# A change to a kernel

A Trainium2 kernel in Tile. Each change is traced through the code before it is run; then its result is given, and at the end why.

## The inputs

From the reference program:

~~~python
D_MODEL = 1024
BATCH = 1
SEQ = 256
DEPTH = 2
GRID_W = 64
CTX_LEN = 256
BLOCK = 128
WINDOW = 128
ROPE_THETA = 10000.0
A_HQ = 8
A_HKV = 2
A_HD = 64
B_H = 4
B_HD = 64
B_VD = 2 * B_HD
C_HQ = 8
C_HKV = 2
C_HD = 128
N_EXPERTS = 16
N_GROUPS = 4
EXPERTS_PER_GROUP = N_EXPERTS // N_GROUPS
TOP_K = 2
D_EXPERT = 512
N_EVEN = (DEPTH + 1) // 2
N_ODD = DEPTH // 2
ALPHA = (2 * DEPTH) ** 0.25
BETA = (8 * DEPTH) ** -0.25
LN_EPS = 1e-5
QK_EPS = 1e-6
SUBLN_EPS = 1e-5
EVEN_SPLITS = (A_HQ * A_HD, A_HKV * A_HD, A_HKV * A_HD, B_H * 2 * B_HD, B_H * 2 * B_HD, B_H * B_VD)
EVEN_IN = sum(EVEN_SPLITS)
EVEN_OUT = A_HQ * A_HD + B_H * B_VD
ODD_SPLITS = (C_HQ * C_HD, C_HKV * C_HD, C_HKV * C_HD)
ODD_IN = sum(ODD_SPLITS)
ODD_OUT = C_HQ * C_HD
kernel_name = 'hybrid_diffusion_window_diff_axial_moe'
_drawn_inputs = setup_inputs
def setup_inputs(seed: int = 0) -> dict:
    key = jax.random.key(seed)
    ks = jax.random.split(key, 25)
    def nrm(k, shape, s):
        return jax.random.normal(k, shape, jnp.float32) * s
    return {
        'x': nrm(ks[0], (BATCH, SEQ, D_MODEL), 1.0),
        'c': nrm(ks[1], (BATCH, D_MODEL), 1.0),
        'ctx': nrm(ks[2], (BATCH, CTX_LEN, D_MODEL), 1.0),
        'c_ctx': nrm(ks[3], (D_MODEL,), 1.0),
        'w_mod': nrm(ks[4], (DEPTH, D_MODEL, 6 * D_MODEL), 0.5 * D_MODEL ** -0.5),
        'b_mod': nrm(ks[5], (DEPTH, 6 * D_MODEL), 0.02),
        'ln_g': 1.0 + nrm(ks[6], (DEPTH, 2, D_MODEL), 0.02),
        'ln_b': nrm(ks[7], (DEPTH, 2, D_MODEL), 0.02),
        'w_in_even': nrm(ks[8], (N_EVEN, D_MODEL, EVEN_IN), D_MODEL ** -0.5),
        'w_out_even': nrm(ks[9], (N_EVEN, EVEN_OUT, D_MODEL), BETA * EVEN_OUT ** -0.5),
        'sink_logits': nrm(ks[10], (N_EVEN, A_HQ), 0.5),
        'lam_q1': nrm(ks[11], (N_EVEN, B_HD), 0.1),
        'lam_k1': nrm(ks[12], (N_EVEN, B_HD), 0.1),
        'lam_q2': nrm(ks[13], (N_EVEN, B_HD), 0.1),
        'lam_k2': nrm(ks[14], (N_EVEN, B_HD), 0.1),
        'subln_g': 1.0 + nrm(ks[15], (N_EVEN, B_VD), 0.02),
        'w_in_odd': nrm(ks[16], (N_ODD, D_MODEL, ODD_IN), D_MODEL ** -0.5),
        'w_out_odd': nrm(ks[17], (N_ODD, ODD_OUT, D_MODEL), BETA * ODD_OUT ** -0.5),
        'q_norm_g': 1.0 + nrm(ks[18], (N_ODD, C_HD), 0.02),
        'k_norm_g': 1.0 + nrm(ks[19], (N_ODD, C_HD), 0.02),
        'w_router': nrm(ks[20], (D_MODEL, N_EXPERTS), D_MODEL ** -0.5),
        'b_router': nrm(ks[21], (N_EXPERTS,), 0.01),
        'w_gate': nrm(ks[22], (DEPTH, N_EXPERTS, D_MODEL, D_EXPERT), D_MODEL ** -0.5),
        'w_up': nrm(ks[23], (DEPTH, N_EXPERTS, D_MODEL, D_EXPERT), D_MODEL ** -0.5),
        'w_down': nrm(ks[24], (DEPTH, N_EXPERTS, D_EXPERT, D_MODEL), BETA * D_EXPERT ** -0.5),
    }
def setup_inputs(seed=0):
    import zlib
    import numpy as np
    out = dict(_drawn_inputs(seed))
    spreads = {}
    factors = {'b_mod': 3.574,
     'sink_logits': 200.0,
     'lam_q1': 5.094,
     'lam_k1': 8.0,
     'lam_q2': 8.0,
     'lam_k2': 8.0,
     'subln_g': 27.693,
     'q_norm_g': 76.123,
     'k_norm_g': 79.739,
     'b_router': 3.593}
    for name, (base, spread) in spreads.items():
        noise = np.random.default_rng([zlib.crc32(name.encode()), seed]).standard_normal(out[name].shape)
        drawn = base * np.exp(spread * noise) if base else spread * noise
        out[name] = jnp.asarray(drawn.astype(out[name].dtype))
    for name, factor in factors.items():
        out[name] = (out[name] * factor).astype(out[name].dtype)
    return out
~~~

## The kernel

This version passes the check below. Parts that the changes do not touch are left out, as marked.

~~~python
import math
import numpy as np
import concourse.bass as bass
import concourse.tile as tile
from concourse import mybir
from concourse.masks import make_identity
F32 = mybir.dt.float32
F32R = mybir.dt.float32r
BF = mybir.dt.bfloat16
I32 = mybir.dt.int32
AF = mybir.ActivationFunctionType
ALU = mybir.AluOpType
AX = mybir.AxisListType
PSUM = bass.MemoryType.PSUM
# ... lines 15 to 17 left out
P = 128
D = 1024
NE = 16
ALPHA = 4.0 ** 0.25
LAM0 = 0.2
BIG = 1.0e6
# ... lines 24 to 37 stand in the diff
def cut(cap):
    out, r = [], 0
    while r < cap:
        n = 128 if cap - r >= 128 else (64 if cap - r >= 64 else 32)
        out.append((r, n))
        r += n
    return out
def const_layout():
    parts, off, start = {}, 0, []
    def add(name, a):
        nonlocal off
        a = np.ascontiguousarray(np.asarray(a, np.float32).reshape(P, -1))
        parts[name] = (len(start) - 1, off - start[-1], a)
        off += a.shape[1]
    def rope_tables(nm, hd):
# ... lines 53 to 57 left out
        cr, sr, cc, sc = np.cos(ar), np.sin(ar), np.cos(ac), np.sin(ac)
# ... lines 59 to 72 left out
    add("i4", np.broadcast_to(4.0 - np.arange(4), (P, 4)))
    add("i16", np.broadcast_to(16.0 - np.arange(16), (P, 16)))
    tk = np.zeros((P, 4, 4))
    tk[:, :, 0] = np.arange(P)[:, None]
# ... lines 77 to 82 stand in the diff
        add(f"dcap{l}", np.broadcast_to(np.array(c["dyn"] + (0,) * (ndyn(l) - len(c["dyn"]))), (P, ndyn(l))))
        nj, jj = [], []
        p = np.arange(P)
        for r0, R in blocks_of(l):
# ... lines 87 to 101 left out
class K:
# ... lines 103 to 109 left out
    def wdma(self, *pairs):
        for dst, src in pairs:
            i = self.nc.sync.dma_start(dst, src)
            if self.last_w is not None:
                self.tc.add_manual_dep(i.ins, self.last_w, NOSYNC, reason="weight order")
# ... lines 115 to 123 left out
        return pool.tile(shape, F32, name=tag, tag=tag, bufs=n)
    def wload(self, src, K, n):
        kk = 2048 // n
        ts = []
# ... lines 128 to 132 left out
    def psum(self, shape, role="acc", dt=F32):
        tag, bufs = self.pmap[role]
        return self.pp.tile(shape, dt, name=tag, tag=tag, bufs=bufs)
    def phase(self, kind):
        if self.c_pp:
            self.c_pp()
        g = self.tc.tile_pool(name=f"pp{self.npp}", bufs=1, space=PSUM)
        self.npp += 1
        self.pp = g.__enter__()
        self.c_pp = lambda: g.__exit__(None, None, None)
# ... lines 143 to 149 stand in the diff
        if len(shape) == 2:
            v = v.rearrange("p (a b) -> p a b", b=shape[1])
        return v
# ... lines 153 to 156 left out
    def tr(self, out, in_, n=128):
        self.nc.tensor.transpose(out, in_, self.ident[:n, :n])
    def rows(self, dst, col, n):
        nc = self.nc
        ps = self.psum([8 * n, P], "tr")
        self.tr(ps, col.rearrange("p a k -> p (a k)"))
        r = self.wk0.tile([8 * n, P], F32, name="cr", tag="cr", bufs=2)
        nc.vector.tensor_copy(r, ps)
        self.ndr += 1
        d = self.dp.tile([8 * n, P], F32, name=f"rows{self.ndr}")
# ... lines 167 to 176 stand in the diff
        r = self.wk0.tile([n, P], F32, name="cr", tag="cr", bufs=2)
        self.load(r, src_rows)
        ps = self.psum([P, n], "tr")
        self.tr(ps, r, n)
        nc.vector.tensor_copy(dst, ps)
    def load(self, dst, src):
        self.nc.sync.dma_start(dst, src)
    def wload1(self, dst, src):
# ... lines 185 to 204 left out
        ps = self.psum([P, 16], "tr")
# ... lines 206 to 221 left out
        for dst, nm in ((self.lng, "ln_g"), (self.lnb, "ln_b")):
# ... lines 223 to 227 left out
        self.load(self.brow16, bass.AP(tensor=a["b_router"].tensor, offset=0, ap=[[0, P], [1, NE]]))
    def rstd(self, out, var, n, eps):
        t = self.sm.tile([P, n], F32, name="ve", tag="ve")
        self.nc.vector.tensor_scalar(t, var, float(eps), None, op0=ALU.add)
        self.nc.gpsimd.tensor_tensor(out, t, self.nhalf[:, :n], op=ALU.pow)
    def mod_load(self, l, r):
        src = self.a["w_mod"][l].rearrange("(k p) n -> p k n", p=P)
# ... lines 235 to 237 left out
        acc = self.wk0.tile([P, 512], F32, name="macc", tag="macc")
# ... lines 239 to 253 left out
        pt = self.psum([P, 4, P], "m")
# ... lines 255 to 277 left out
        nc.vector.scalar_tensor_tensor(s, sc, 1.0, g, op0=ALU.add, op1=ALU.mult)
        nc.vector.scalar_tensor_tensor(b, sc, 1.0, bb, op0=ALU.add, op1=ALU.mult)
        nc.vector.tensor_add(b, b, sh)
    def split(self, hi, lo, src):
        self.nc.scalar.copy(hi, src)
        self.nc.vector.tensor_sub(lo, src, hi)
    def mm3(self, ps, xh, xl, wh, wl, first, last):
        mm = self.nc.tensor.matmul
        mm(ps, xh, wh, start=first, stop=False)
        mm(ps, xh, wl, start=False, stop=False)
        mm(ps, xl, wh, start=False, stop=last)
# ... lines 289 to 321 left out
        kk = 2
        ts = []
# ... lines 324 to 331 left out
        ps = self.psum([P, n], "acc")
# ... lines 333 to 336 left out
        ps = self.psum([P, n], "acc")
# ... lines 338 to 344 left out
        ov = out.rearrange("p (h d) -> p h d", d=hd)
        zv = z.rearrange("p (h d) -> p h d", d=hd)
        cb = c[:, None, :].to_broadcast([P, nh, hd])
        nc.vector.tensor_tensor(ov, zv, cb, op=ALU.mult)
# ... lines 349 to 356 left out
        src = self.a["w_in_even"][0].rearrange("(k p) n -> p k n", p=P)
# ... lines 358 to 361 left out
        ts = []
# ... lines 363 to 398 left out
        self.load(self.sink, bass.AP(tensor=a["sink_logits"].tensor, offset=0, ap=[[0, P], [1, 8]]))
        self.lq = ap.tile([P, 4, 64], F32, name="lq")
        for i, nm in enumerate(("lam_q1", "lam_k1", "lam_q2", "lam_k2")):
# ... lines 402 to 410 left out
        nc.vector.tensor_copy(self.mk[:, 1], self.const("m1"))
# ... lines 412 to 420 left out
    def attn_a(self, part, g, qk, v, oT):
        nc, wk, sm = self.nc, self.wk, self.sm
        mk = self.mk
        k0, nk = (0, 512) if part == 0 else (256, 256)
        nkt = nk // P
        for i in range(2):
            pr = 2 * g + i
            nsk = self.nsk[:, 2 * pr:2 * pr + 2]
            for tt in range(2):
                t = 2 * part + tt
                pss = []
                st = sm.tile([P, 5, 2], F32, name="st", tag="st")
# ... lines 433 to 453 left out
                PT = []
# ... lines 455 to 469 left out
        nc, wk, sm = self.nc, self.wk, self.sm
        k0, nk = (0, 512) if part == 0 else (256, 256)
        nkt = nk // P
        st = sm.tile([P, 2, 8], F32, name="stb", tag="stb")
# ... lines 474 to 495 left out
            aT = wk.tile([P, nkt, P], F32, name="aT", tag="PT", bufs=4)
# ... lines 497 to 507 left out
        pt = self.psum([P, 2, P], "tr")
# ... lines 509 to 517 left out
        for i, nm in enumerate(("q_norm_g", "k_norm_g")):
# ... lines 519 to 531 left out
    def odd(self, get_h, oT, pre):
        nc, a = self.nc, self.a
        ap, wk, sm = self.ap, self.wk, self.sm
# ... lines 535 to 581 left out
        for h in range(8):
            kv = h // 4
            PT = wk.tile([P, 4, 256], F32, name="PT", tag="big", bufs=2)
# ... lines 585 to 602 left out
    def norm(self, z, act=False):
        nc, sm = self.nc, self.sm
        bs = sm.tile([P, 2, 6], F32, name="bs", tag="bs")
        for h in range(2):
            nc.vector.bn_stats(bs[:, h], z[:, 512 * h:512 * h + 512])
        mv = sm.tile([P, 4], F32, name="mv", tag="mv")
        nc.vector.bn_aggr(mv[:, 0:2], bs)
        self.rstd(mv[:, 2:3], mv[:, 1:2], 1, 1e-5)
        if act:
            nc.vector.scalar_tensor_tensor(mv[:, 3:4], mv[:, 0:1], -1.0, mv[:, 2:3], op0=ALU.mult, op1=ALU.mult)
            nc.scalar.activation(z, z, AF.Identity, scale=mv[:, 2:3], bias=mv[:, 3:4])
        else:
            nc.vector.tensor_scalar(z, z, mv[:, 0:1], mv[:, 2:3], op0=ALU.subtract, op1=ALU.mult)
    def out_load(self, l):
        src = (self.a["w_out_even"], self.a["w_out_odd"])[l][0]
        return self.wload(src.rearrange("(k p) n -> p k n", p=P), 8, D)
    def out_proj(self, l, ts, w, oT, rows, h2d, score):
        nc, wk = self.nc, self.wkb
        for t in ts:
# ... lines 622 to 634 left out
            for hh in range(2):
                pt = self.psum([P, 4, P], "tr")
# ... lines 637 to 647 left out
            sc = score[:, t, :]
            nc.scalar.activation(sc, ps, AF.Exp, scale=-1.0)
            nc.vector.tensor_scalar(sc, sc, 1.0, None, op0=ALU.add)
            nc.vector.reciprocal(sc, sc)
# ... lines 652 to 658 stand in the diff
            self.nc.vector.tensor_copy(G[:, 3 * c], self.mvec(l, c, 2))
            self.affine(G[:, 3 * c + 1], G[:, 3 * c + 2], self.lng[:, 2 * l], self.lnb[:, 2 * l],
                        self.mvec(l, c, 4), self.mvec(l, c, 3))
# ... lines 662 to 673 left out
    def route_a(self, l, T, s, rp):
        nc, sm = self.nc, self.sm
        V = nc.vector
# ... lines 677 to 686 stand in the diff
        sv = sel.rearrange("p t (g i) -> p (t g) i", i=4)
        p6 = t_("p6", G, 6)
        TT(p6[:, :, 0:3], sv[:, :, 0:1].to_broadcast([P, G, 3]), sv[:, :, 1:4], op=ALU.add)
# ... lines 690 to 693 left out
        m1 = t_("m1", T, 1)
# ... lines 695 to 710 left out
        TT(A, o[0], o[1], op=ALU.add)
        Ab = t_("Ab", T, NE, dt=BF)
        V.tensor_copy(Ab, A)
        pr = self.psum([P, T, NE], "ix")
        for t in range(T):
            for u in range(t + 1):
                nc.tensor.matmul(pr[:, t, :], self.onesb if u < t else self.trib, Ab[:, u, :], start=u == 0, stop=u == t)
# ... lines 718 to 747 stand in the diff
        V.tensor_reduce(pos, gt, axis=AX.X, op=ALU.add)
        iota = self.const("iota")
        PM = t_("PM", ND, ND)
        TT(PM, pos[:, None, :].to_broadcast([P, ND, ND]), iota[:, 0:ND][:, :, None].to_broadcast([P, ND, ND]), op=ALU.is_equal)
# ... lines 752 to 805 stand in the diff
            for r0, R in cut(cap):
                dd = self.sp.tile([P, T, P], BF, name="dd", tag="dd")
                nj = P // R
                nc.vector.tensor_tensor(dd.rearrange("p t (j r) -> p t j r", r=R),
                                        iota[:, r0:r0 + R][:, None, None, :].to_broadcast([P, T, nj, R]),
                                        rt["Rs"][:, :, sc:sc + 1][:, :, :, None].to_broadcast([P, T, nj, R]), op=ALU.is_equal)
# ... lines 812 to 819 stand in the diff
        c = self.sm.tile([P, n, 4], F32, name="ixc", tag="ixc", bufs=2)
        nc.vector.tensor_copy(c, pi)
        nc.vector.tensor_add(w[:, 0], c[:, :, 0], c[:, :, 1])
        nc.vector.tensor_scalar(w[:, 1], c[:, :, 3], -8192.0, 8192.0, op0=ALU.mult, op1=ALU.add)
        nc.vector.tensor_add(w[:, 0], w[:, 0], w[:, 1])
        nc.vector.tensor_copy(gi, w[:, 0])
        nc.vector.tensor_add(w[:, 2], w[:, 0], c[:, :, 2])
        if nj is not None:
            nc.vector.tensor_tensor(w[:, 2], w[:, 2], nj, op=ALU.mult)
            nc.vector.tensor_tensor(w[:, 2], w[:, 2], jj, op=ALU.add)
        nc.vector.tensor_copy(si, w[:, 2])
    def expert_load(self, l, kind, i):
# ... lines 832 to 835 left out
        for nm in ("w_gate", "w_up", "w_down"):
            K = 4 if nm == "w_down" else 8
            if kind == "s":
                src = a[nm][l][CAPS[l]["first"] + i].rearrange("(k p) f -> p k f", p=P)
# ... lines 840 to 843 left out
    def gather(self, xg, gi, R, h2d, NT):
        self.nc.gpsimd.indirect_dma_start(out=xg[:R, :], out_offset=None, in_=h2d[:, :], in_offset=IOA(ap=gi[:R, :], axis=0),
                                          bounds_check=NT - 1, oob_is_err=False)
    def scatter(self, y, si, R, yd, NT):
        nj = P // R
        self.nc.gpsimd.indirect_dma_start(out=yd.rearrange("r (j w) -> (r j) w", j=nj), out_offset=IOA(ap=si, axis=0),
                                          in_=y, in_offset=None, bounds_check=2 * NT * nj - 1, oob_is_err=False)
    def xgT(self, xg, R):
        nc = self.nc
        xt = self.ep.tile([P, 8, R], F32, name="xt", tag="xt")
        kb = min(8, 512 // R)
        for k0 in range(0, 8, kb):
            pt = self.psum([P, kb, R], "tr")
            for k in range(kb):
                self.tr(pt[:, k, :], xg[:R, P * (k0 + k):P * (k0 + k) + P], R)
            nc.any.tensor_copy(xt[:, k0:k0 + kb, :], pt)
        return xt
    def hidden(self, xt, R, gate, up):
        nc, ep = self.nc, self.ep
        aT = ep.tile([P, 4, R], F32, name="aT", tag="aT")
# ... lines 864 to 878 left out
        W = 8 * R
        q = 512 // W
        ps = self.psum([P, W])
        for k in range(8):
            for j in range(2 * q):
                src = gate(k) if j < q else up(k)
                jj = j % q
                nc.tensor.matmul(ps[R * j:R * j + R, :], xt[:, k, :], src[:, W * jj:W * jj + W],
                                 start=k == 0, stop=k == 7, tile_position=(0, R * j), skip_group_check=True)
        gu = ep.tile([P, W], F32, name="gu", tag="gu")
        nc.any.tensor_copy(gu, ps)
        n = W // P
        pt = self.psum([P, n, 2, q, R], "tr")
        for i in range(n):
            self.tr(pt[:, i].rearrange("p a b c -> p (a b c)"), gu[:, P * i:P * i + P])
        sg = ep.tile([P, n, q, R], F32, name="sgs", tag="sg")
        nc.scalar.activation(sg, pt[:, :, 0], AF.Sigmoid)
# ... lines 896 to 948 stand in the diff
        rt = self.rt
        ro = self.gp.tile([P, NE, T, T], F32, name=f"ro{l}")
        fl = self.gp.tile([P, NE, T], F32, name=f"fl{l}")
        for b in range(T):
            for t in range(T):
                nc.vector.scalar_tensor_tensor(ro[:, :, b, t], rt["rk"][:, t, :], -128.0 * b, rt["cap"], op0=ALU.add, op1=ALU.subtract)
            nc.vector.tensor_scalar(fl[:, :, b], rt["ov"], -128.0 * b, None, op0=ALU.add)
        fi = self.gp.tile([P, NE, T], I32, name=f"fi{l}")
# ... lines 957 to 963 stand in the diff
        NT = P * T
        v = nc.values_load(self.ovi[0:1, 0:1], min_val=0, max_val=512)
        ro, fi, k2 = prep
        rod, fid, k2d = self.rod[l], self.fid[l], self.k2d[l]
        tok = self.const("tok", 4, 4)
        iota = self.const("iota")
        with tc.If(v > 0):
# ... lines 971 to 973 left out
            with tc.For_i(0, NE, 1) as e, tc.tile_pool(name=f"ov{l}", bufs=2) as vp:
                fl = vp.tile([1, T], I32, name="fl")
                nc.sync.dma_start(fl, fid[bass.ds(e, 1)])
                for b in range(T):
                    fv = nc.values_load(fl[0:1, b:b + 1], min_val=0, max_val=512)
                    with tc.If(fv > 0):
                        rs = vp.tile([P, T, T], F32, name="rs")
# ... lines 981 to 1022 stand in the diff
        for k in range(2):
            self.nc.scalar.dma_start(y[:, k], yd[k * NT + P * t:k * NT + P * t + P, :])
        return y
    def combine(self, t, y, rg2):
        nc = self.nc
        nc.scalar.activation(y[:, 0], y[:, 0], AF.Copy, scale=self.gate[:, t, 0:1])
        nc.vector.scalar_tensor_tensor(y[:, 1], y[:, 1], self.gate[:, t, 1:2], y[:, 0], op0=ALU.mult, op1=ALU.add)
        nc.vector.tensor_mul(y[:, 1], y[:, 1], rg2[:, t // 2])
        nc.vector.tensor_add(self.xs[:, t, :], self.xs[:, t, :], y[:, 1])
        self.norm(self.xs[:, t, :], True)
    def scale_rows(self, T, r, alpha):
# ... lines 1034 to 1041 stand in the diff
            if u < 2:
                self.attn_a(part, u, *unit[u], oT)
            else:
# ... lines 1045 to 1064 left out
    def run(self):
        tc, nc, a = self.tc, self.nc, self.a
        def pool(name, bufs=1, side="left", **kw):
            g = tc.tile_pool(name=name, bufs=bufs, side=side, **kw)
            return g.__enter__(), lambda: g.__exit__(None, None, None)
        self.cp, c_cp = pool("cp")
        self.sm, c_sm = pool("sm", 4)
        self.wk0, c_wk0 = pool("wk0", 1)
        ring, c_ring = pool("ring")
        self.ring_add(ring, RING)
        self.gp, c_gp = pool("gp")
# ... lines 1076 to 1083 stand in the diff
        xsp, c_xs = pool("xs", side="right")
        self.xs = xsp.tile([P, 4, D], F32, name="xs")
        self.setup()
        c_fp = None
        for l in range(2):
            T = 4 if l == 0 else 2
            NT = P * T
            self.score = self.gp.tile([P, T, NE], F32, name=f"score{l}")
# ... lines 1092 to 1109 left out
            if l == 0:
# ... lines 1111 to 1120 left out
                oT = op.tile([P, 8, 512], F32, name="oT", tag="xo")
                w = self.even(h, oT, c_h, right)
                ts = (0, 1, 2, 3)
            else:
                self.phase("attn")
                s1, b1 = self.in_cols(1, False)
# ... lines 1127 to 1133 stand in the diff
                def get_h(t):
                    return self.tile_hT(self.xs[:, t, :], t, s1, b1)
                self.odd(get_h, oT, pre)
# ... lines 1137 to 1142 left out
                ts = (0, 1)
            if l == 0:
                c_wk()
# ... lines 1146 to 1152 stand in the diff
            if c_fp:
                c_fp()
            ring3, c_ring3 = pool(f"ring3{l}") if RING3[l] else (None, lambda: None)
            if RING3[l]:
# ... lines 1157 to 1194 stand in the diff
        c_wk()
        c_fp()
        c_xs()
# ... lines 1198 to 1202 left out
_OUT = (1, 256, 1024)
def build(tc, *args):
    K(tc, dict(zip(_INS + ["cst", "out"], args))).run()
def kernel(**inputs):
# ... lines 1207 to 1210 left out
    for name in _INS + ["cst"]:
        a = CONST if name == "cst" else np.ascontiguousarray(inputs[name])
        arrays[f"in_{name}_dram"] = a
        args.append(nc.dram_tensor(f"in_{name}_dram", a.shape, mybir.dt.from_np(a.dtype), kind="ExternalInput").ap())
    args.append(nc.dram_tensor("out_0_dram", _OUT, F32, kind="ExternalOutput").ap())
# ... lines 1216 to 1219 left out
~~~

## The check

Each version is built for the chip and then run in the instruction-level simulator with its race detector on. The run must end, and the outputs must be finite and agree with the reference within bounds. A version can fail by a data race, a semaphore race, a deadlock, NaN or inf, wrong values, a read of memory that it has not written, or a refusal by the build. The simulator fills memory that was never written with NaN and refuses most reads of bytes that still belong to an earlier tile. Tile gives a tile its slot at its first write; tiles of one tag take their slots in the order in which the code first writes them, while other ready work may be reordered; a deadlock over slots is found when the kernel is built.

## Change 1, to the kernel above

~~~diff
--- before.py
+++ after.py
@@ -24,14 +24,14 @@
 NEG = -1.0e30
 RING = 6
 RING2 = 6
-RING3 = (1, 2)
+RING3 = (1, 0)
 CAPS = (
     {"first": 13, "static": (128, 32, 64),
      "dyn": (256, 160, 160, 128, 96, 64, 64, 32, 32, 32, 32, 32, 32),
      "order": (1, 6, 0, 7, 2, 8, 3, 9, 4, 10, 5, 11, 12)},
-    {"first": 0, "static": (64, 192),
-     "dyn": (128, 96, 64, 64, 32, 32, 32, 32, 32, 32, 32),
-     "order": (0, 4, 1, 5, 2, 6, 3, 7, 8, 9, 10)},
+    {"first": 11, "static": (32, 32, 32),
+     "dyn": (192, 128, 96, 64, 64, 64, 32, 32, 32, 32),
+     "order": (6, 0, 7, 1, 8, 2, 3, 4, 5, 9)},
 )
 def ndyn(l):
     return NE - len(CAPS[l]["static"])
@@ -77,6 +77,9 @@
     tk[:, :, 1] = 128.0 * np.arange(4)[None, :]
     tk[:, :, 3] = 1.0
     add("tok", tk)
+    p = np.arange(P)
+    for R in (128, 64, 32):
+        add(f"jm{R}", p[:, None] // R == np.arange(P // R)[None, :])
     for l in range(2):
         c = CAPS[l]
         add(f"scap{l}", np.broadcast_to(np.array(c["static"]), (P, NE - ndyn(l))))
@@ -143,7 +146,8 @@
         if kind == "attn":
             self.pmap = {"s": ("s", 2), "tr": ("tr", 2), "o": ("o", 1), "acc": ("acc", 2), "m": ("m", 1)}
         else:
-            self.pmap = {"acc": ("acc", 4), "tr": ("tr", 3), "ix": ("ix", 1)}
+            self.pmap = {"acc": ("acc", 4), "tr": ("tr", 3), "ix": ("ix", 1)} if kind == "moe0" else \
+                {"acc": ("acc", 3), "tr": ("tr", 2), "ix": ("ix", 1), "c": ("c", 2)}
     def const(self, name, *shape):
         part, o, n = CL[name]
         v = self.cst[part][:, o:o + n]
@@ -167,10 +171,22 @@
         nc.scalar.dma_start(d, r)
         self.load(dst.rearrange("p a d -> p (a d)"),
                   d.rearrange("a b -> (a b)")[None, :].to_broadcast([P, n * D]))
-    def ln_rows(self, l, i, pool, nm, chain=False):
-        r = pool.tile([P, 2, D], F32, name=nm)
+    def rows_cut(self, dst, col):
+        nc = self.nc
+        ps = self.psum([8, P], "tr")
+        self.tr(ps, col.rearrange("p a k -> p (a k)"))
+        r = self.wk0.tile([8, P], F32, name="cr", tag="cr", bufs=2)
+        nc.vector.tensor_copy(r, ps)
+        d = self.dp.tile([1, D], F32, name="rowc")
+        nc.scalar.dma_start(d.rearrange("o (k p) -> (o k) p", p=P), r)
+        for R, v in dst.items():
+            W = D * R // P
+            for j in range(P // R):
+                self.load(v[R * j:R * j + R, :], d[:, W * j:W * j + W].to_broadcast([R, W]))
+    def ln_rows(self, l, i, pool, nm, tags=None):
+        r = [pool.tile([P, D], F32, name=f"{nm}{j}", tag=(tags or (nm + "0", nm + "1"))[j]) for j in range(2)]
         for j, src in enumerate(("ln_g", "ln_b")):
-            (self.wload1 if chain else self.load)(r[:, j], bass.AP(tensor=self.a[src].tensor, offset=(2 * l + i) * D, ap=[[0, P], [1, D]]))
+            (self.wload1 if tags else self.load)(r[j], bass.AP(tensor=self.a[src].tensor, offset=(2 * l + i) * D, ap=[[0, P], [1, D]]))
         return r
     def cols(self, dst, src_rows, n):
         nc = self.nc
@@ -652,7 +668,10 @@
             h2 = wk.tile([P, D], F32, name="h2", tag="h2")
             nc.vector.tensor_mul(h2, self.xs[:, t, :], G2)
             nc.vector.tensor_add(h2, h2, B2)
-            nc.scalar.dma_start(h2d[P * t:P * t + P, :], h2)
+            if l == 0:
+                nc.scalar.dma_start(h2d[P * t:P * t + P, :], h2)
+            else:
+                self.split(self.h2s[0][:, t], self.h2s[1][:, t], h2)
     def mid_rows(self, l, n, pool):
         G = self.wk0.tile([P, 3 * n, 8], F32, name="G", tag="Gc")
         for c in range(n):
@@ -677,10 +696,10 @@
         TT = V.tensor_tensor
         def t_(name, *shape, dt=F32):
             return rp.tile([P] + list(shape), dt, name=name)
-        RH = t_("RH", T, NE, 4, dt=BF)
+        RH = t_("RH", T, NE, 4 + l, dt=BF)
         tok = self.const("tok", 4, 4)
         for t in range(T):
-            V.tensor_copy(RH[:, t], tok[:, t][:, None, :].to_broadcast([P, NE, 4]))
+            V.tensor_copy(RH[:, t, :, 0:4], tok[:, t][:, None, :].to_broadcast([P, NE, 4]))
         sel = t_("sel", T, NE)
         TT(sel, s, self.brow16[:, None, :].to_broadcast([P, T, NE]), op=ALU.add)
         G = 4 * T
@@ -718,30 +737,73 @@
         V.tensor_scalar(A, A, -BIG, BIG, op0=ALU.mult, op1=ALU.add)
         rk = t_("rk", T, NE)
         TT(rk, pr, A, op=ALU.add)
+        NS = NE - ndyn(l)
+        st = CAPS[l]["first"]
+        Rs = t_("Rs", T, NE)
+        V.tensor_copy(Rs[:, :, 0:NS], rk[:, :, st:st + NS])
+        if l == 0:
+            V.tensor_scalar(RH[:, :, 0:NS, 2], o[1][:, :, st:st + NS], float(P * T), None, op0=ALU.mult)
+        self.rt = dict(Rs=Rs, RH=RH, rk=rk, o=o, Ab=Ab, s=s)
+    def pieces(self, dst, src, tmp):
+        V = self.nc.vector
+        V.tensor_copy(dst(0), src)
+        V.tensor_tensor(tmp, src, dst(0), op=ALU.subtract)
+        V.tensor_copy(dst(1), tmp)
+        V.tensor_tensor(tmp, tmp, dst(1), op=ALU.subtract)
+        V.tensor_copy(dst(2), tmp)
+    def gates(self, l, T, rp):
+        V = self.nc.vector
+        TT = V.tensor_tensor
+        o, s = self.rt["o"], self.rt["s"]
+        def t_(name, *shape, dt=F32):
+            return rp.tile([P] + list(shape), dt, name=name)
+        g = t_("g", T, 2)
+        m1 = t_("m1c", T, 1)
+        tmp = t_("tmp", T, NE)
+        for i in range(2):
+            TT(tmp, o[i], s, op=ALU.mult)
+            V.tensor_reduce(g[:, :, i], tmp, axis=AX.X, op=ALU.add)
+        V.tensor_reduce(m1[:, :, 0], g, axis=AX.X, op=ALU.add)
+        V.reciprocal(m1, m1)
+        gate = self.gp.tile([P, T, 2], F32, name=f"gate{l}")
+        TT(gate, g, m1.to_broadcast([P, T, 2]), op=ALU.mult)
+        if l == 0:
+            self.gate = gate
+            return
+        gE = t_("gE", T, NE)
+        TT(gE, o[0], gate[:, :, 0:1].to_broadcast([P, T, NE]), op=ALU.mult)
+        TT(tmp, o[1], gate[:, :, 1:2].to_broadcast([P, T, NE]), op=ALU.mult)
+        TT(gE, gE, tmp, op=ALU.add)
+        self.rt["gE"] = gE
+        NS = NE - ndyn(l)
+        st = CAPS[l]["first"]
+        RH = self.rt["RH"]
+        self.pieces(lambda i: RH[:, :, 0:NS, 2 + i], gE[:, :, st:st + NS], tmp[:, :, 0:NS])
+    def route_b(self, l, T, rp):
+        nc = self.nc
+        V = nc.vector
+        TT = V.tensor_tensor
+        Rs, RH, rk, o, Ab = [self.rt[k] for k in ("Rs", "RH", "rk", "o", "Ab")]
         ND, NS = ndyn(l), NE - ndyn(l)
         st = CAPS[l]["first"]
-        d0 = NS if st == 0 else 0
-        Rs = t_("Rs", T, NE)
-        V.tensor_copy(Rs[:, :, 0:NS], rk[:, :, st:st + NS])
-        V.tensor_scalar(RH[:, :, 0:NS, 2], o[1][:, :, st:st + NS], float(P * T), None, op0=ALU.mult)
-        self.rt = dict(Rs=Rs, RH=RH, rk=rk, o=o, Ab=Ab, s=s)
-    def route_b(self, l, T, rp):
-        nc = self.nc
-        V = nc.vector
-        TT = V.tensor_tensor
-        Rs, RH, rk, o, Ab, s = [self.rt[k] for k in ("Rs", "RH", "rk", "o", "Ab", "s")]
-        ND, NS = ndyn(l), NE - ndyn(l)
-        st = CAPS[l]["first"]
-        d0 = NS if st == 0 else 0
         def t_(name, *shape, dt=F32):
             return rp.tile([P] + list(shape), dt, name=name)
+        def others(name, v):
+            if st == 0:
+                return v[:, :, NS:NE]
+            if st + NS == NE:
+                return v[:, :, 0:st]
+            c = t_(name, v.shape[1], ND)
+            V.tensor_copy(c[:, :, 0:st], v[:, :, 0:st])
+            V.tensor_copy(c[:, :, st:ND], v[:, :, st + NS:NE])
+            return c
         pc = self.psum([P, NE], "ix")
         for t in range(T):
             nc.tensor.matmul(pc, self.onesb, Ab[:, t, :], start=t == 0, stop=t == T - 1)
-        cnt = t_("cnt", NE)
-        V.tensor_copy(cnt, pc)
+        cnt = t_("cnt", 1, NE)
+        V.tensor_copy(cnt[:, 0], pc)
         key = t_("key", ND)
-        V.scalar_tensor_tensor(key, cnt[:, d0:d0 + ND], 16.0, self.const("i16")[:, 0:ND], op0=ALU.mult, op1=ALU.add)
+        V.scalar_tensor_tensor(key, others("cntD", cnt)[:, 0], 16.0, self.const("i16")[:, 0:ND], op0=ALU.mult, op1=ALU.add)
         gt = t_("gt", ND, ND)
         TT(gt, key[:, None, :].to_broadcast([P, ND, ND]), key[:, :, None].to_broadcast([P, ND, ND]), op=ALU.is_gt)
         pos = t_("pos", ND)
@@ -752,54 +814,53 @@
         TT(gt, PM, iota[:, 0:ND][:, None, :].to_broadcast([P, ND, ND]), op=ALU.mult)
         idf = t_("idf", ND)
         V.tensor_reduce(idf, gt, axis=AX.X, op=ALU.add)
+        V.tensor_scalar(key, idf, float(st), float(NS), op0=ALU.is_ge, op1=ALU.mult)
         self.ids = self.gp.tile([P, ND], I32, name=f"ids{l}")
-        V.tensor_scalar(self.ids, idf, float(d0), None, op0=ALU.add)
+        TT(self.ids, idf, key, op=ALU.add)
+        second = others("secD", o[1] if l == 0 else self.rt["gE"])
+        rkD = others("rkD", rk)
         K2 = t_("K2", T, ND)
         big = t_("big", ND, ND)
         for t in range(T):
-            for dst, srcv in ((Rs[:, :, NS:NE], rk), (K2, o[1])):
-                TT(big, PM, srcv[:, t, d0:d0 + ND][:, None, :].to_broadcast([P, ND, ND]), op=ALU.mult)
+            for dst, srcv in ((Rs[:, :, NS:NE], rkD), (K2, second)):
+                TT(big, PM, srcv[:, t][:, None, :].to_broadcast([P, ND, ND]), op=ALU.mult)
                 V.tensor_reduce(dst[:, t], big, axis=AX.X, op=ALU.add)
-        V.tensor_scalar(RH[:, :, NS:NE, 2], K2, float(P * T), None, op0=ALU.mult)
+        if l == 0:
+            V.tensor_scalar(RH[:, :, NS:NE, 2], K2, float(P * T), None, op0=ALU.mult)
+        else:
+            self.pieces(lambda i: RH[:, :, NS:NE, 2 + i], K2, big[:, 0:T, :])
         self.rt.update(PM=PM, cnt=cnt, big=big)
     def route_c(self, l, T, rp):
-        nc = self.nc
-        V = nc.vector
+        V = self.nc.vector
         TT = V.tensor_tensor
         ND, NS = ndyn(l), NE - ndyn(l)
         st = CAPS[l]["first"]
-        d0 = NS if st == 0 else 0
-        rk, o, s, PM, cnt, big = [self.rt[k] for k in ("rk", "o", "s", "PM", "cnt", "big")]
+        PM, cnt, big = [self.rt[k] for k in ("PM", "cnt", "big")]
         def t_(name, *shape, dt=F32):
             return rp.tile([P] + list(shape), dt, name=name)
-        g = t_("g", T, 2)
-        m1 = t_("m1c", T, 1)
-        tmp = t_("tmp", T, NE)
-        for i in range(2):
-            TT(tmp, o[i], s, op=ALU.mult)
-            V.tensor_reduce(g[:, :, i], tmp, axis=AX.X, op=ALU.add)
-        V.tensor_reduce(m1[:, :, 0], g, axis=AX.X, op=ALU.add)
-        V.reciprocal(m1, m1)
-        self.gate = self.gp.tile([P, T, 2], F32, name=f"gate{l}")
-        TT(self.gate, g, m1.to_broadcast([P, T, 2]), op=ALU.mult)
         cap = t_("cap", NE)
+        capD = t_("capD", ND)
         V.tensor_copy(cap[:, st:st + NS], self.const(f"scap{l}"))
         TT(big, PM.rearrange("p s e -> p e s"), self.const(f"dcap{l}")[:, None, :].to_broadcast([P, ND, ND]), op=ALU.mult)
-        V.tensor_reduce(cap[:, d0:d0 + ND], big, axis=AX.X, op=ALU.add)
+        V.tensor_reduce(capD, big, axis=AX.X, op=ALU.add)
+        if st:
+            V.tensor_copy(cap[:, 0:st], capD[:, 0:st])
+        if st < ND:
+            V.tensor_copy(cap[:, st + NS:NE], capD[:, st:ND])
         ov = t_("ov", NE)
-        TT(ov, cnt, cap, op=ALU.subtract)
+        TT(ov, cnt[:, 0], cap, op=ALU.subtract)
         V.tensor_scalar(ov, ov, 0.0, None, op0=ALU.max)
         ovs = t_("ovs", 1)
         V.tensor_reduce(ovs, ov, axis=AX.X, op=ALU.max)
         self.ovi = self.gp.tile([P, 1], I32, name=f"ovi{l}")
         V.tensor_copy(self.ovi, ovs)
         self.rt.update(cap=cap, ov=ov)
-    def block_index(self, l, T, slots, b, gi, si):
+    def block_index(self, l, T, slots, b, ixs):
         nc = self.nc
         iota = self.const("iota")
         rt = self.rt
         n = sum(len(cut(cap)) for _, _, cap in slots)
-        pi = self.psum([P, n, 4], "ix")
+        pi = self.psum([P, n, 4 + l], "ix")
         j = 0
         for kind, i, cap in slots:
             sc = i if kind == "s" else NE - ndyn(l) + i
@@ -812,8 +873,19 @@
                 for t in range(T):
                     nc.tensor.matmul(pi[:, j, :], dd[:, t, :], rt["RH"][:, t, sc, :], start=t == 0, stop=t == T - 1)
                 j += 1
-        self.finish_index(gi[:, b:b + n], si[:, b:b + n], pi, n, self.const(f"nj{l}")[:, b:b + n], self.const(f"jj{l}")[:, b:b + n])
+        x, y = [v[:, b:b + n] for v in ixs]
+        if l == 0:
+            self.finish_index(x, y, pi, n, self.const(f"nj{l}")[:, b:b + n], self.const(f"jj{l}")[:, b:b + n])
+        else:
+            self.finish_gate(x, y, pi, n)
         return b + n
+    def finish_gate(self, tok, gate, pi, n):
+        nc = self.nc
+        c = self.sm.tile([P, n, 5], F32, name="ixc", tag="ixc", bufs=2)
+        nc.vector.tensor_copy(c, pi)
+        nc.vector.tensor_add(tok, c[:, :, 0], c[:, :, 1])
+        nc.vector.tensor_add(gate, c[:, :, 2], c[:, :, 3])
+        nc.vector.tensor_add(gate, gate, c[:, :, 4])
     def finish_index(self, gi, si, pi, n, nj, jj):
         nc = self.nc
         w = self.sm.tile([P, 4, n], F32, name="ix", tag="ix", bufs=2)
@@ -896,53 +968,125 @@
         nc.vector.tensor_mul(sg, sg, pt[:, :, 0])
         nc.vector.tensor_mul(aT.rearrange("p (b i) r -> p i b r", b=q), sg, pt[:, :, 1])
         return aT
-    def down(self, aT, R, w):
+    def down(self, aT, R, w, out):
         nc = self.nc
         nj = P // R
         W = D // nj
-        y = self.ep.tile([P, W], F32, name="y", tag="y")
         if R == 128:
             for n in range(2):
                 ps = self.psum([P, 512])
                 for k in range(4):
                     nc.tensor.matmul(ps, aT[:, k, :], w(k)[:, 512 * n:512 * n + 512], start=k == 0, stop=k == 3)
-                nc.any.tensor_copy(y[:, 512 * n:512 * n + 512], ps)
+                out(ps, slice(512 * n, 512 * n + 512))
         else:
             ps = self.psum([P, W])
             for k in range(4):
                 for j in range(nj):
                     nc.tensor.matmul(ps[R * j:R * j + R, :], aT[:, k, :], w(k)[:, W * j:W * j + W],
                                      start=k == 0, stop=k == 3, tile_position=(0, R * j), skip_group_check=True)
-            nc.any.tensor_copy(y, ps)
-        return y
+            out(ps, slice(0, W))
+    def rows_out(self, R):
+        y = self.ep.tile([P, D * R // P], F32, name="y", tag="y")
+        return y, lambda ps, cs: self.nc.any.tensor_copy(y[:, cs], ps)
+    def pick(self, dd, R, T):
+        nc = self.nc
+        xt = self.ep.tile([P, 8, R], F32, name="xt", tag="xt")
+        kb = min(8, 512 // R)
+        for k0 in range(0, 8, kb):
+            pt = self.psum([P, kb, R], "tr")
+            for k in range(kb):
+                ks = slice(P * (k0 + k), P * (k0 + k) + P)
+                for t in range(T):
+                    for i in range(2):
+                        nc.tensor.matmul(pt[:, k, :], self.h2s[i][:, t, ks], dd[:, t, :R],
+                                         start=t == 0 and i == 0, stop=t == T - 1 and i == 1)
+            nc.any.tensor_copy(xt[:, k0:k0 + kb, :], pt)
+        return xt
+    def put_out(self, R, gate):
+        nc, ep = self.nc, self.ep
+        W = D * R // P
+        yh = ep.tile([P, W], F32R, name="yh", tag="yh")
+        yl = ep.tile([P, W], F32R, name="yl", tag="yl")
+        def out(ps, cs):
+            n = cs.stop - cs.start
+            t = ep.tile([P, n], F32, name="yt", tag="yt")
+            nc.vector.scalar_tensor_tensor(t, ps, gate, self.rg[R][:, cs], op0=ALU.mult, op1=ALU.mult)
+            nc.scalar.copy(yh[:, cs], t)
+            nc.vector.tensor_sub(yl[:, cs], t, yh[:, cs])
+        return (yh, yl), out
+    def put(self, ys, R, tok, T):
+        nc = self.nc
+        W = D * R // P
+        nj = P // R
+        m = self.const(f"jm{R}")
+        dt = self.sp.tile([P, nj, P * T], F32R, name="dt", tag="dt", bufs=1)
+        for j in range(nj):
+            nc.vector.tensor_scalar(dt[:, j], self.const("iota")[:, 0:P * T], tok, m[:, j:j + 1], op0=ALU.is_equal, op1=ALU.mult)
+        for t in range(T):
+            for n in range(2):
+                ps = self.psum([P, 512], "c")
+                w = min(W, 512)
+                for c in range(512 * n, 512 * n + 512, w):
+                    for i in range(2):
+                        nc.tensor.matmul(ps[:, c % 512:c % 512 + w], dt[:, c // W, P * t:P * t + P], ys[i][:, c % W:c % W + w],
+                                         start=i == 0, stop=i == 1, skip_group_check=True)
+                x = self.xs[:, t, 512 * n:512 * n + 512]
+                nc.vector.tensor_add(x, x, ps)
     def moe(self, l, T, h2d, yd, rp, later):
+        nc = self.nc
         NT = P * T
         slots = slots_of(l)
         nb = len(blocks_of(l))
-        gi = self.gp.tile([P, nb], I32, name=f"gi{l}")
-        si = self.gp.tile([P, nb], I32, name=f"si{l}")
+        ixs = [self.gp.tile([P, nb], I32 if l == 0 else F32, name=f"ix{i}{l}") for i in range(2)]
         b = [0]
-        def run(part):
+        def onehots(part):
+            out = []
             for kind, i, cap in part:
+                sc = i if kind == "s" else NE - ndyn(l) + i
+                for r0, R in cut(cap):
+                    dd = self.sp.tile([P, T, R], F32R, name="ddr", tag="ddr", bufs=4)
+                    nc.vector.tensor_tensor(dd, self.const("iota")[:, r0:r0 + R][:, None, :].to_broadcast([P, T, R]),
+                                            self.rt["Rs"][:, :, sc:sc + 1].to_broadcast([P, T, R]), op=ALU.is_equal)
+                    out.append(dd)
+            return out
+        def run(part, dds=None):
+            for slot in part:
+                kind, i, cap = slot
                 wg, wu, wd = self.expert_load(l, kind, i)
+                dd = dds or (onehots([slot]) if l else None)
                 for r0, R in cut(cap):
-                    xg = self.xg[b[0] % len(self.xg)]
-                    self.gather(xg, gi[:, b[0]:b[0] + 1], R, h2d, NT)
-                    xt = self.xgT(xg, R)
+                    x, z = [v[:, b[0]:b[0] + 1] for v in ixs]
+                    if l == 0:
+                        xg = self.xg[b[0] % len(self.xg)]
+                        self.gather(xg, x, R, h2d, NT)
+                        xt = self.xgT(xg, R)
+                        y, out = self.rows_out(R)
+                    else:
+                        xt = self.pick(dd.pop(0), R, T)
+                        y, out = self.put_out(R, z)
                     aT = self.hidden(xt, R, wg, wu)
-                    y = self.down(aT, R, wd)
-                    self.scatter(y, si[:, b[0]:b[0] + 1], R, yd, NT)
+                    self.down(aT, R, wd, out)
+                    if l == 0:
+                        self.scatter(y, z, R, yd, NT)
+                    else:
+                        self.put(y, R, x, T)
                     b[0] += 1
         NS = NE - ndyn(l)
         self.route_a(l, T, self.score, rp)
-        n = self.block_index(l, T, slots[:NS], 0, gi, si)
-        run(slots[:NS])
+        dds = onehots(slots[:NS]) if l else None
+        if l:
+            self.gates(l, T, rp)
+            later()
+        n = self.block_index(l, T, slots[:NS], 0, ixs)
+        run(slots[:NS], dds)
         self.route_b(l, T, rp)
         for lo, hi in ((NS, NS + 3), (NS + 3, NS + 8), (NS + 8, len(slots))):
-            n = self.block_index(l, T, slots[lo:hi], n, gi, si)
+            n = self.block_index(l, T, slots[lo:hi], n, ixs)
         run(slots[NS:NS + 2])
+        if not l:
+            self.gates(l, T, rp)
+            later()
         self.route_c(l, T, rp)
-        later()
         run(slots[NS + 2:])
     def overflow_prep(self, l, T):
         nc = self.nc
@@ -957,7 +1101,10 @@
         nc.vector.tensor_scalar(fl, fl, 0.0, None, op0=ALU.max)
         nc.vector.tensor_copy(fi, fl)
         k2 = self.gp.tile([P, NE, T], F32, name=f"k2{l}")
-        nc.vector.tensor_scalar(k2, rt["o"][1].rearrange("p t e -> p e t"), float(P * T), None, op0=ALU.mult)
+        if l == 0:
+            nc.vector.tensor_scalar(k2, rt["o"][1].rearrange("p t e -> p e t"), float(P * T), None, op0=ALU.mult)
+        else:
+            nc.vector.tensor_copy(k2, rt["gE"].rearrange("p t e -> p e t"))
         return ro, fi, k2
     def overflow(self, l, T, h2d, yd, prep):
         tc, nc, a = self.tc, self.nc, self.a
@@ -981,42 +1128,54 @@
                         nc.sync.dma_start(rs.rearrange("p b t -> p (b t)"), rod[bass.ds(e, 1)].rearrange("o p x -> (o p) x"))
                         kk = vp.tile([P, T], F32, name="kk")
                         nc.sync.dma_start(kk, k2d[bass.ds(e, 1)].rearrange("o p t -> (o p) t"))
-                        rh = vp.tile([P, T, 4], BF, name="rh")
-                        nc.vector.tensor_copy(rh, tok[:, 0:T])
-                        nc.vector.tensor_copy(rh[:, :, 2], kk)
+                        rh = vp.tile([P, T, 4 + l], BF, name="rh")
+                        nc.vector.tensor_copy(rh[:, :, 0:4], tok[:, 0:T])
+                        if l == 0:
+                            nc.vector.tensor_copy(rh[:, :, 2], kk)
+                        else:
+                            k3 = vp.tile([P, T], F32, name="k3")
+                            self.pieces(lambda i: rh[:, :, 2 + i], kk, k3)
                         dd = vp.tile([P, T, P], BF, name="dd")
-                        nc.vector.tensor_tensor(dd, iota[:, 0:P][:, None, :].to_broadcast([P, T, P]),
-                                                rs[:, b][:, :, None].to_broadcast([P, T, P]), op=ALU.is_equal)
-                        pi = self.psum([P, 1, 4], "tr")
+                        eq = (iota[:, 0:P][:, None, :].to_broadcast([P, T, P]), rs[:, b][:, :, None].to_broadcast([P, T, P]))
+                        nc.vector.tensor_tensor(dd, *eq, op=ALU.is_equal)
+                        pi = self.psum([P, 1, 4 + l], "ix")
                         for t in range(T):
                             nc.tensor.matmul(pi[:, 0, :], dd[:, t, :], rh[:, t, :], start=t == 0, stop=t == T - 1)
-                        gi = vp.tile([P, 1], I32, name="gi")
-                        si = vp.tile([P, 1], I32, name="si")
-                        self.finish_index(gi, si, pi, 1, None, None)
-                        xg = vp.tile([P, D], F32, name="xg", bufs=1)
-                        nc.vector.memset(xg, 0.0)
-                        self.gather(xg, gi, P, h2d, NT)
-                        xt = self.xgT(xg, P)
+                        ix = [vp.tile([P, 1], F32 if l else I32, name=f"ix{i}") for i in range(2)]
+                        if l == 0:
+                            self.finish_index(*ix, pi, 1, None, None)
+                            xg = vp.tile([P, D], F32, name="xg", bufs=1)
+                            nc.vector.memset(xg, 0.0)
+                            self.gather(xg, ix[0], P, h2d, NT)
+                            xt = self.xgT(xg, P)
+                        else:
+                            self.finish_gate(*ix, pi, 1)
+                            ddr = self.sp.tile([P, T, P], F32R, name="ddr", tag="ddr", bufs=4)
+                            nc.vector.tensor_tensor(ddr, *eq, op=ALU.is_equal)
+                            xt = self.pick(ddr, P, T)
                         def part(nm):
                             kp = 4 if nm == "w_down" else 8
                             n = 4096 // kp
                             s = a[nm][l][bass.ds(e, 1)].rearrange("o (k p) f -> p (o k) f", p=P)
                             def get(k):
-                                w = vp.tile([P, n], F32, name="wv" + nm, tag=f"wv{n}", bufs=2)
+                                w = self.ep.tile([P, n], F32, name="wv" + nm, tag="xt" if kp == 4 else "gu")
                                 nc.sync.dma_start(w, s[:, k, :])
                                 return w
                             return get
                         aT = self.hidden(xt, P, part("w_gate"), part("w_up"))
                         wd = part("w_down")
-                        y = self.ep.tile([P, D], F32, name="y", tag="y")
+                        y, out = self.rows_out(P) if l == 0 else self.put_out(P, ix[1])
                         pss = [self.psum([P, 512]) for _ in range(2)]
                         for k in range(4):
                             w = wd(k)
                             for n in range(2):
                                 nc.tensor.matmul(pss[n], aT[:, k, :], w[:, 512 * n:512 * n + 512], start=k == 0, stop=k == 3)
                         for n in range(2):
-                            nc.vector.tensor_copy(y[:, 512 * n:512 * n + 512], pss[n])
-                        self.scatter(y, si, P, yd, NT)
+                            out(pss[n], slice(512 * n, 512 * n + 512))
+                        if l == 0:
+                            self.scatter(y, ix[1], P, yd, NT)
+                        else:
+                            self.put(y, P, ix[0], T)
     def combine_load(self, t, T, yd):
         NT = P * T
         y = self.wtile([P, 2, D])
@@ -1034,8 +1193,8 @@
         nc = self.nc
         for t in range(T):
             x = self.xs[:, t, :]
-            nc.vector.scalar_tensor_tensor(x, x, alpha, r[:, 0], op0=ALU.mult, op1=ALU.mult)
-            nc.vector.scalar_tensor_tensor(x, r[:, 1], alpha, x, op0=ALU.mult, op1=ALU.add)
+            nc.vector.scalar_tensor_tensor(x, x, alpha, r[0], op0=ALU.mult, op1=ALU.mult)
+            nc.vector.scalar_tensor_tensor(x, r[1], alpha, x, op0=ALU.mult, op1=ALU.add)
     def even(self, h, oT, c_h, right):
         unit = {}
         def attn(u, part):
@@ -1076,8 +1235,8 @@
         self.dp, c_dp = pool("dr", space=DRAM)
         dp = self.dp
         self.phase("attn")
-        self.h2d = [dp.tile([512, D], F32, name="h2d0"), dp.tile([256, D], F32, name="h2d1")]
-        yd = [dp.tile([1024, D], F32, name="yd0"), dp.tile([512, D], F32, name="yd1")]
+        self.h2d = dp.tile([512, D], F32, name="h2d")
+        yd = dp.tile([1024, D], F32, name="yd")
         self.rod = [dp.tile([NE, P, t * t], F32, name=f"rod{t}") for t in (4, 2)]
         self.fid = [dp.tile([NE, t], I32, name=f"fid{t}") for t in (4, 2)]
         self.k2d = [dp.tile([NE, P, t], F32, name=f"k2d{t}") for t in (4, 2)]
@@ -1127,7 +1286,7 @@
                 self.odd_setup()
                 oT = op.tile([P, 8, 256], F32, name="oT", tag="xo")
                 order = (2, 3, 0, 1)
-                ys = {t: self.combine_load(t, 4, yd[0]) for t in order}
+                ys = {t: self.combine_load(t, 4, yd) for t in order}
                 pre += [self.chunk(w_in, c, 512) for c in (0, 512)] + [self.out_load(1)]
                 for t in order:
                     self.combine(t, ys[t], rg2)
@@ -1146,7 +1305,10 @@
                 c_ap()
                 ring2, c_ring2 = pool("ring2")
                 self.ring_add(ring2, RING2, 2)
-            self.out_proj(l, ts, w, oT, self.mid, self.h2d[l], self.score)
+            if l == 1:
+                h2p, c_h2 = pool("h2p")
+                self.h2s = [h2p.tile([P, 2, D], F32R, name=f"h2s{i}") for i in range(2)]
+            self.out_proj(l, ts, w, oT, self.mid, self.h2d, self.score)
             rp, c_rp = pool(f"rp{l}")
             for c in cl:
                 c()
@@ -1157,38 +1319,45 @@
                 self.ring_add(ring3, RING3[l], 7)
             self.fp, c_fp = pool(f"fp{l}", side="right")
             fp = self.fp
-            lp, c_lp = pool(f"lp{l}", side="right")
-            self.phase("moe")
+            self.phase(f"moe{l}")
             self.sp, c_sp = pool(f"sp{l}", 2, side="right")
             self.ep, c_ep = pool(f"ep{l}", 2, side="right")
-            xp, c_xp = pool(f"xp{l}", side="right")
-            self.xg = [xp.tile([P, D], F32, name=f"xg{i}") for i in range(3)]
-            for x in self.xg:
-                nc.gpsimd.memset(x, 0.0)
-            rg2 = fp.tile([P, T // 2, D], F32, name="rg2")
+            if l == 0:
+                xp, c_xp = pool(f"xp{l}", side="right")
+                self.xg = [xp.tile([P, D], F32, name=f"xg{i}") for i in range(3)]
+                for x in self.xg:
+                    nc.gpsimd.memset(x, 0.0)
+                rg2 = fp.tile([P, T // 2, D], F32, name="rg2")
+            else:
+                self.rg = {R: fp.tile([P, D * R // P], F32, name=f"rg{R}") for R in (128, 64, 32)}
             def later():
                 G = self.wk0.tile([P, T // 2, 8], F32, name="G", tag="Gc")
                 for c in range(T // 2):
                     nc.vector.tensor_copy(G[:, c], self.mvec(l, c, 5))
-                self.rows(rg2, G, T // 2)
-                self.scale_rows(T, self.ln_rows(l, 0, lp, "lnB", True), ALPHA)
-            self.moe(l, T, self.h2d[l], yd[l], rp, later)
+                if l == 0:
+                    self.rows(rg2, G, T // 2)
+                else:
+                    self.rows_cut(self.rg, G)
+                r = self.ln_rows(l, 0, self.ep, "lnB", ("xt", "y") if l == 0 else ("yh", "yl"))
+                self.scale_rows(T, r, ALPHA)
+            self.moe(l, T, self.h2d, yd, rp, later)
             self.ring_drop(ring3)
             c_ring3()
             if l == 0:
                 w_in = a["w_in_odd"][0]
                 pre = [self.chunk(w_in, 1024, 512)]
-            c_xp()
+                c_xp()
             prep = self.overflow_prep(l, T)
-            self.overflow(l, T, self.h2d[l], yd[l], prep)
+            self.overflow(l, T, self.h2d, yd, prep)
             c_rp()
+            if l == 1:
+                c_h2()
             c_ep()
             c_sp()
-            c_lp()
         self.wk, c_wk = pool("wkc", 2)
         r = self.ln_rows(1, 1, self.wk, "lnC")
         for t in range(2):
-            self.combine(t, self.combine_load(t, 2, yd[1]), rg2)
+            self.norm(self.xs[:, t, :], True)
         self.scale_rows(2, r, 1.0)
         for t in range(2):
             nc.sync.dma_start(a["out"][0][P * t:P * t + P, :], self.xs[:, t, :])
~~~

### Trace

1. Hunks in order.
- Constants: `RING3[1]` becomes 0; layer 1 has st=11, NS=3, ND=13, ten dynamic caps.
- `const_layout`: masks `jm128/64/32`.
- `pmap`: moe1 is acc 3, tr 2, ix 1, c 2.
- `rows_cut`: new `rowc`, fills `rg[R]`; `ln_rows` returns two tagged tiles.
- `out_proj`: layer 1 splits `h2` into `h2s`.
- `route_a`: `RH` width 4+l.
- `pieces`, `gates`, `others`, `ids`, `capD`: new routing.
- `block_index`, `finish_gate`: `pi` [P,n,5].
- `down`, `pick`, `put_out`, `put`, `moe`: tags ddr, dt, yh, yl, yt, c.
- Overflow: `k2`, `rh`, role ix, weights under tags xt and gu.
- `run`: pool h2p, `lp` removed, `xp` for layer 0 only, final `norm` replaces `combine`.

2. PSUM. Does moe1 fit? 3+2+1+2 = 8 banks, if each tile is one bank. `pick`'s `pt` is kb·R = 4·128, 8·64 or 8·32 floats, at most 512. `put`'s is 512. Overflow holds two `pss` of the three acc slots. The R=128 path of `hidden` is left out, so its acc count cannot be read.

3. Index mapping. Layer 1: `others` copies experts 0..10 to columns 0..10 and 14,15 to columns 11,12. `is_ge` 11 times 3 sends idf 10→10, 11→14, 12→15. `cap[:, 0:11]`, `cap[:, 11:14]` (scap) and `cap[:, 14:16]` cover all sixteen. Layer 0: st+NS = 16 gives the view 0:13, idf ≥ 13 never holds, and `st < ND` is false, with 0:13 and 13:16 written. The slot ranges (3,6), (6,11), (11,13) cover the 10 dynamic slots. The three smallest experts get cap 0 and go to overflow.

4. Is column 4 of `RH` written before it is read? `route_a` writes 0:4. `gates` writes `RH[:, :, 0:NS, 2 + i]` for i=0..2 before the static `block_index`, which reads only sc=0..2. `route_b` writes `NS:NE` before the dynamic calls. The scratch `big[:, 0:T, :]` is [P,2,13], the shape of `K2`. In overflow, `pieces` fills `rh[:, :, 2..4]`. Three bf16 pieces carry 24 bits of the gate, and the tokens p and 128t are exact in bf16.

5. `pick` accumulation. For R=32, kb=8: group k runs (t,i) = (0,0) start, (0,1), (1,0), (1,1) stop into columns 32k..32k+31. Does the start of group k+1 spoil group k? The Trainium skill, PSUM — Partial Sum Buffer, says a first matmul clears the bank's written bits but not its data, and that matmuls complete in program order. Group k has ended by then, so its sum stays. `h2s[i][:, t]` is written by `split` for ts=(0,1), matching T=2. The output is xt[d,r] = Σ h2[token,d]·dd[token,r], the layout `xgT` gave; empty rows come out as zero.

6. `put` by hand.
- R=32: W=256, w=256; c = 0, 256, 512, 768 gives j = 0..3, PSUM columns 0, 256, 0, 256, and `ys` columns 0:256.
- R=64: W=512, j=n.
- R=128: W=1024, j=0, `ys` columns 512n.
`down` puts output columns W·j on partitions R·j, and `jm` selects exactly those partitions. `tok` is repeated on each of the nj groups by the `(j r)` broadcast in `block_index`. An empty row has tok 0 and gate 0, so `t` is zero and token 0 gains nothing. `iota[:, 0:256]` is within the range that layer 0's cap of 256 reads (r0=128, R=128). Both pointer scalars are F32, and `tensor_add(x, x, ps)` has one PSUM input.

7. `rg[R]`. `rows_cut` stores column (k p) of the vector into `rowc`, then loads `d[:, W*j:W*j+W]` to partitions R·j..R·j+R for every j, so all 128 partitions of each tile are written. `rowc` is a pool tile, so Tile orders the scalar-queue store before the sync loads. `G[:, 0]` is the vector that `rg2[:, t // 2]` held for t=0,1.

8. Order on `xs`. The old sequence was scale, add, norm. In layer 1 `later()` now runs before `run(slots[:NS], dds)`, so scaling precedes every `put`; `h2` was taken in `out_proj` before both. The final `norm` follows overflow. Each add is a read-modify-write on a tracked tile.

9. Slot cycles.
- ddr (4 slots): three static tiles are written up front and freed by `pick`, which needs only `h2s`, tr and xt. The list `dds` has lengths 3, 2, 1 at its three tests, never empty. A dynamic slot takes at most two (192 = 128+64).
- yh/yl: the `lnB` tiles take the first slots and are freed by `scale_rows`, which waits on no expert.
- Layer 0, xt/y: the chained loads need a slot from an earlier block, whose weights stand earlier in the chain; their release needs only `scale_rows`.
- Overflow: `xt` holds one xt slot and is dead after `hidden`; `wd(0..3)` rotate through two 4 KiB slots. Gate and up share two gu slots.
- ix (1 slot): `pi` is copied to `ixc` at once. dt (1 slot) is freed by its own matmuls.
No tile waits on a later tile of its tag.

10. SBUF, layer 1, per partition. Added: h2s 16, rg 7, yh+yl 16, yt 4, dt 4, ddr 4 = 51 KiB. Removed: xg 12, rg2 4, lp 8, y 8, overflow weights 12 and xg 4, plus two ring slots. The expert phase does not grow noticeably. During `out_proj` h2p adds 16 KiB against pools that are left out, so no total can be formed. h2p opens just before `rp` and closes just after it. `ring_drop` is left out; the printed line already supplies `None` for a zero count.

11. float32r operands. `ddr`, `dt`, `yh`, `yl`, `h2s` are written by VectorE or ScalarE, never by DMA, so no casting DMA arises; the `lnB` tiles sharing those tags are F32. The Trainium skill, PSUM — Partial Sum Buffer, notes that such matmuls force the full column group; these outputs span 128 partitions. Both operands of each matmul share the dtype. On compare results written as float32r, the Trainium skill does not say. The hi+lo pair keeps the value close to fp32 and the one-hots are exact.

12. Overflow, layer 1. `k2` carries `gE`, written in `gates`. Rows come from rk − 128b − cap, negative for tokens already served and huge for unchosen ones, so no token is added twice.

13. Weighing. No printed line yields a fault. The open risks are a build refusal (space at h2p, float32r rules) and, lower, the unseen acc count. The riskiest new access is the in-place add into `xs` from shared banks; it is closed by `start=i == 0, stop=i == 1` per column group and by `later()` standing before `run`. The version is expected to pass.

Verdict before the run: it passes the check (chance of passing: 66 in 100).

### Result

The version passed the check.

## Why change 1 passed

A near version failed with a data race:

~~~text
PsumBankConflict: PSUM bank conflict (core 0): PE WRITE(c_7148) and the earlier PE WRITE(c_7148) both use PSUM bank 6, partitions 0-31, and nothing orders them: the earlier instruction is PE instruction #3054 and engine PE is only synchronized with PE instructions through #3047. PSUM collision: two Tensor Engine matmuls from different row tiles (stationary operands at SBUF partitions 0 and 32, tiling mode 32x128) write the same PSUM bank quadrant (partitions 0-127 and 0-127) without ordering. The PE array runs different row tiles of one tiling mode concurrently; on trn2 this is NRT error 1004 (PSUM_COLLISION) at 4 or more fp32 columns per matmul and silently wrong sums at 1-2 columns.
[cut]
~~~

From that version to this one:

~~~diff
--- before.py
+++ after.py
@@ -78,4 +78,7 @@
     tk[:, :, 3] = 1.0
     add("tok", tk)
+    p = np.arange(P)
+    for R in (128, 64, 32):
+        add(f"jm{R}", p[:, None] // R == np.arange(P // R)[None, :])
     for l in range(2):
         c = CAPS[l]
@@ -1015,18 +1018,17 @@
         nc = self.nc
         W = D * R // P
-        dt = self.sp.tile([P, P * T], F32R, name="dt", tag="dt")
-        nc.vector.tensor_scalar(dt, self.const("iota")[:, 0:P * T], tok, None, op0=ALU.is_equal)
+        nj = P // R
+        m = self.const(f"jm{R}")
+        dt = self.sp.tile([P, nj, P * T], F32R, name="dt", tag="dt", bufs=1)
+        for j in range(nj):
+            nc.vector.tensor_scalar(dt[:, j], self.const("iota")[:, 0:P * T], tok, m[:, j:j + 1], op0=ALU.is_equal, op1=ALU.mult)
         for t in range(T):
-            ts = slice(P * t, P * t + P)
             for n in range(2):
                 ps = self.psum([P, 512], "c")
-                if W >= 512:
-                    parts = [(0 if W == D else R * n, slice(512 * n, 512 * n + 512) if W == D else slice(0, 512), slice(0, 512))]
-                else:
-                    parts = [(R * (2 * n + j), slice(0, W), slice(W * j, W * j + W)) for j in range(2)]
-                for r, src, dst in parts:
+                w = min(W, 512)
+                for c in range(512 * n, 512 * n + 512, w):
                     for i in range(2):
-                        kw = {} if R == P else dict(tile_position=(r, 0), skip_group_check=True)
-                        nc.tensor.matmul(ps[:, dst], dt[r:r + R, ts], ys[i][r:r + R, src], start=i == 0, stop=i == 1, **kw)
+                        nc.tensor.matmul(ps[:, c % 512:c % 512 + w], dt[:, c // W, P * t:P * t + P], ys[i][:, c % W:c % W + w],
+                                         start=i == 0, stop=i == 1, skip_group_check=True)
                 x = self.xs[:, t, 512 * n:512 * n + 512]
                 nc.vector.tensor_add(x, x, ps)
~~~

The riskiest place is `put`, which adds expert rows of height R back into `xs` through the new role `c`. For R=32 one [P,512] tile, one bank, takes two column groups of W=256. The near version cut the operands by partition, `dt[r:r + R, ts]` with `tile_position=(r, 0)` and r = R·(2n+j), so n=0 used r=0 and r=32. That fits the message: stationary operands at SBUF partitions 0 and 32, mode 32x128, both writing `c_7148` in bank 6. The Trainium skill, PSUM — Partial Sum Buffer, gives the same rule: different row tiles may not use one bank at once, even in disjoint columns. Message and page agree on error 1004.

The passing version reads `dt[:, c // W, ...]` and `ys[i][:, ...]` over all 128 partitions with no `tile_position`, so there is one row tile and the matmuls land in program order. The mask `m[:, j:j + 1]` from `jm{R}` zeroes every partition outside group j, so the wider contraction adds only zeros times finite values; `put_out` writes all partitions of `yh` and `yl`. The tiled matmuls in `down` and `hidden` use `tile_position=(0, R * j)`, column tiles on disjoint partitions, which that page allows. A run on a chip: not run.

The trace in hindsight. The forecast was right. Step 6 decided it: the `jm` mask and the columns of `put` (R=32: j=0..3, PSUM columns 0, 256, 0, 256) recount correctly. Step 3's "three smallest experts" holds only among the thirteen dynamic experts, since experts 11 to 13 keep their static cap of 32 whatever their load. The trace never asked about row tiles sharing a bank; step 13 named `start`/`stop` and `later()` as closing lines, which close other risks, while this one is closed by the full-partition operands. Steps 2, 9 and 10 rested on left-out lines (`hidden` for R=128, the `wload1` chain, pools, `ring_drop`), and step 6 inferred the width of `iota`. The result settles space at `h2p`, the acc count, slot cycles and the build's acceptance of float32r writes; float32r accuracy is settled for the simulator only.

To carry over. Where a change packs several matmuls into one PSUM tile, check the start partition of each stationary operand: different row tiles of one tiling mode may not write the same bank quadrant unordered, even in disjoint columns. Full-partition operands with a zeroing mask keep them in one row tile.
